# Weight split reuse: storing the hi/lo weight parts to DRAM at first use and loading them back later, with new look-ahead and buffer accounting

A Trainium2 kernel in Tile, reviewed for correctness before it was run.

## The reference

~~~python
import jax, jax.numpy as jnp
from jax import lax
import numpy as np
D_MODEL = 1024
BATCH = 1
SEQ = 2048
DEPTH = 1
MIX_WIDTH = D_MODEL
HGRN_WIDTH = MIX_WIDTH // 2
HGRN_HEADS = 4
HGRN_HEAD_DIM = HGRN_WIDTH // HGRN_HEADS
GLA_VAL = MIX_WIDTH - HGRN_WIDTH
GLA_HEADS = 4
GLA_KEY = GLA_VAL // 2
GLA_DK = GLA_KEY // GLA_HEADS
GLA_DV = GLA_VAL // GLA_HEADS
GLA_RANK = 16
GLA_GATE_NORM = 16.0
IN_SIZES = (HGRN_WIDTH, HGRN_WIDTH, HGRN_WIDTH, HGRN_WIDTH,
            GLA_KEY, GLA_KEY, GLA_VAL, GLA_VAL, GLA_RANK)
IN_DIM = sum(IN_SIZES)
CHUNK = 64
D_FF = 2816
CONV_W = 3
N_MOD = 6
EPS = 1e-6
kernel_name = "hybrid_hgrn2_gla_convffn_adaln"
def rms_norm(x, g):
    xf = x.astype(jnp.float32)
    y = xf * lax.rsqrt(jnp.mean(xf * xf, axis=-1, keepdims=True) + EPS)
    return (y * g.astype(jnp.float32)).astype(x.dtype)
def chunk_gated_linear_attention(q, k, v, log_a):
    B, S, H, DK = q.shape
    DV = v.shape[-1]
    N = S // CHUNK
    def to_chunks(t):
        return t.astype(jnp.float32).reshape(B, N, CHUNK, H, t.shape[-1]).transpose(0, 3, 1, 2, 4)
    q, k, v, g = to_chunks(q), to_chunks(k), to_chunks(v), to_chunks(log_a)
    b = jnp.cumsum(g, axis=3)
    b_last = b[:, :, :, -1:, :]
    ref = b[:, :, :, CHUNK // 2:CHUNK // 2 + 1, :]
    scores = jnp.einsum('bhncd,bhnsd->bhncs', q * jnp.exp(b - ref), k * jnp.exp(ref - b))
    causal = jnp.tril(jnp.ones((CHUNK, CHUNK), dtype=bool))
    scores = jnp.where(causal, scores, 0.0)
    o = jnp.einsum('bhncs,bhnse->bhnce', scores, v)
    u = jnp.einsum('bhncd,bhnce->nbhde', k * jnp.exp(b_last - b), v)
    decay = jnp.exp(b_last[:, :, :, 0, :]).transpose(2, 0, 1, 3)
    def step(state, inp):
        a_n, u_n = inp
        return a_n[..., None] * state + u_n, state
    s0 = jnp.zeros((B, H, DK, DV), jnp.float32)
    _, s_prev = lax.scan(step, s0, (decay, u))
    o = o + jnp.einsum('bhncd,nbhde->bhnce', q * jnp.exp(b), s_prev)
    return o.transpose(0, 2, 3, 1, 4).reshape(B, S, H, DV)
def gated_head_norm(o, gate, g):
    B, S = o.shape[:2]
    o = rms_norm(o, g).reshape(B, S, -1)
    return o * jax.nn.silu(gate.astype(jnp.float32))
def causal_dwconv(u, w, bias):
    S = u.shape[1]
    up = jnp.pad(u, ((0, 0), (CONV_W - 1, 0), (0, 0)))
    y = bias
    for j in range(CONV_W):
        y = y + up[:, j:j + S, :] * w[j]
    return y
def setup_inputs(seed: int = 0) -> dict:
    key = jax.random.key(seed)
    ks = jax.random.split(key, 20)
    f32 = jnp.float32
    nrm = lambda k, shape, s: jax.random.normal(k, shape, f32) * s
    L, D = DEPTH, D_MODEL
    return {
        "x": nrm(ks[0], (BATCH, SEQ, D), 1.0),
        "c": nrm(ks[1], (BATCH, D), 1.0),
        "ln1_g": 1.0 + nrm(ks[2], (L, D), 0.02),
        "ln2_g": 1.0 + nrm(ks[3], (L, D), 0.02),
        "w_ada": nrm(ks[4], (L, D, N_MOD * D), 0.5 * D ** -0.5),
        "b_ada": nrm(ks[5], (L, N_MOD * D), 0.01),
        "w_in": nrm(ks[6], (L, D, IN_DIM), D ** -0.5),
        "lb_params": nrm(ks[7], (L, HGRN_WIDTH), 0.1),
        "w_gk": nrm(ks[8], (L, GLA_RANK, GLA_KEY), GLA_RANK ** -0.5),
        "b_gk": nrm(ks[9], (L, GLA_KEY), 0.01),
        "gn_a": 1.0 + nrm(ks[10], (L, HGRN_HEAD_DIM), 0.02),
        "gn_b": 1.0 + nrm(ks[11], (L, GLA_DV), 0.02),
        "w_out": nrm(ks[12], (L, MIX_WIDTH, D), MIX_WIDTH ** -0.5),
        "w_up": nrm(ks[13], (L, D, 2 * D_FF), D ** -0.5),
        "conv_w": nrm(ks[14], (L, CONV_W, 2 * D_FF), CONV_W ** -0.5),
        "conv_b": nrm(ks[15], (L, 2 * D_FF), 0.01),
        "w_down": nrm(ks[16], (L, D_FF, D), D_FF ** -0.5),
        "lnf_g": 1.0 + nrm(ks[17], (D,), 0.02),
    }
def reference(x, c, ln1_g, ln2_g, w_ada, b_ada, w_in, lb_params, w_gk, b_gk,
              gn_a, gn_b, w_out, w_up, conv_w, conv_b, w_down, lnf_g):
    B, S, _ = x.shape
    split_idx = np.cumsum(IN_SIZES)[:-1].tolist()
    sm = jax.nn.softmax(lb_params.astype(jnp.float32), axis=0)
    lower_bounds = jnp.cumsum(sm, axis=0) - sm[0]
    cond = jax.nn.silu(c)
    for l in range(DEPTH):
        mod = jnp.einsum('bd,de->be', cond, w_ada[l]) + b_ada[l]
        sh1, sc1, gt1, sh2, sc2, gt2 = jnp.split(mod[:, None, :], N_MOD, axis=-1)
        h = rms_norm(x, ln1_g[l]) * (1.0 + sc1) + sh1
        p = jnp.einsum('bsd,de->bse', h, w_in[l])
        qa, fa, ia, ga, qb, kb, vb, gb, rb = jnp.split(p, split_idx, axis=-1)
        fa = fa.astype(jnp.float32)
        lb = lower_bounds[l]
        log_f = jnp.log(lb + (1.0 - lb) * jax.nn.sigmoid(fa))
        k_a = (1.0 - lb) * jax.nn.sigmoid(-fa)
        hs = (B, S, HGRN_HEADS, HGRN_HEAD_DIM)
        o_a = chunk_gated_linear_attention(qa.reshape(hs), k_a.reshape(hs), ia.reshape(hs), log_f.reshape(hs))
        o_a = gated_head_norm(o_a, ga, gn_a[l])
        gk = jnp.einsum('bsr,rk->bsk', rb.astype(jnp.float32), w_gk[l].astype(jnp.float32)) + b_gk[l]
        log_alpha = jax.nn.log_sigmoid(gk) / GLA_GATE_NORM
        ks_ = (B, S, GLA_HEADS, GLA_DK)
        q_b = qb.astype(jnp.float32) * GLA_DK ** -0.5
        o_b = chunk_gated_linear_attention(q_b.reshape(ks_), kb.reshape(ks_),
                                           vb.reshape(B, S, GLA_HEADS, GLA_DV), log_alpha.reshape(ks_))
        o_b = gated_head_norm(o_b, gb, gn_b[l])
        o = jnp.concatenate([o_a, o_b], axis=-1).astype(x.dtype)
        x = x + gt1 * jnp.einsum('bse,ed->bsd', o, w_out[l])
        h = rms_norm(x, ln2_g[l]) * (1.0 + sc2) + sh2
        u = jnp.einsum('bsd,df->bsf', h, w_up[l])
        u = causal_dwconv(u, conv_w[l], conv_b[l])
        a, v = jnp.split(u, 2, axis=-1)
        x = x + gt2 * jnp.einsum('bsf,fd->bsd', jax.nn.silu(a) * v, w_down[l])
    return rms_norm(x, lnf_g)
_first_inputs = setup_inputs
def setup_inputs(seed=0):
    import zlib
    import numpy as np
    out = dict(_first_inputs(seed))
    spreads = {}
    factors = {}
    for name, (base, spread) in spreads.items():
        noise = np.random.default_rng([zlib.crc32(name.encode()), seed]).standard_normal(out[name].shape)
        drawn = base * np.exp(spread * noise) if base else spread * noise
        out[name] = __import__('jax').numpy.asarray(drawn.astype(out[name].dtype))
    for name, factor in factors.items():
        out[name] = (out[name] * factor).astype(out[name].dtype)
    return out
_narrow_inputs = setup_inputs
def setup_inputs(seed=0):
    out = dict(_narrow_inputs(seed))
    wider = {'ln1_g': 7.15,
     'ln2_g': 11.0,
     'b_ada': 5.18,
     'b_gk': 12.0,
     'gn_a': 12.0,
     'gn_b': 12.0,
     'conv_b': 12.0,
     'lnf_g': 3.23}
    for name, times in wider.items():
        mean = out[name].mean()
        out[name] = (mean + times * (out[name] - mean)).astype(out[name].dtype)
    return out
_drawn_inputs = setup_inputs
def setup_inputs(seed=0):
    import zlib
    import numpy as np
    out = dict(_drawn_inputs(seed))
    spreads = {}
    factors = {'b_gk': 6.178}
    for name, (base, spread) in spreads.items():
        noise = np.random.default_rng([zlib.crc32(name.encode()), seed]).standard_normal(out[name].shape)
        drawn = base * np.exp(spread * noise) if base else spread * noise
        out[name] = __import__('jax').numpy.asarray(drawn.astype(out[name].dtype))
    for name, factor in factors.items():
        out[name] = (out[name] * factor).astype(out[name].dtype)
    return out
~~~

## The kernel before

This version passed the check below.

Parts that the change does not touch are left out, as marked.

~~~python
from collections import defaultdict
from contextlib import ExitStack
import concourse.bass as bass
import concourse.tile as tile
from concourse import mybir
from concourse.masks import make_identity
from concourse._compat import with_exitstack
F32 = mybir.dt.float32
F32R = mybir.dt.float32r
U8 = mybir.dt.uint8
AF = mybir.ActivationFunctionType
ALU = mybir.AluOpType
AX = mybir.AxisListType
ENG = mybir.EngineType
P = 128
S = 2048
D = 1024
KD = D // P
DFF = 2816
NF = DFF // P
T = 512
NT = T // P
NSUB = S // T
CH = 64
HC = CH // 2
RK = 16
GW = T + RK
LEAD = 96
WBUF = 1152
EPS = 1e-6
TINY = 2.0 ** -63
SET_SIGMOID, SET_LNEXP, SET_SILU = 2, 6, 18
FILL = 5
DOWN_ORDER = list(range(FILL, NF)) + list(range(FILL))
DOWN_PAIRS = (6, 5)
DOWN_AT = (0, 6)
W_LOAD, W_PREP = 4, 2
def in_names():
    n = [f"f{h}" for h in range(4)]
    n += ["q0"] + [f"ia{i}" for i in range(4)] + ["q1", "q2", "q3"]
    n += ["kb0", "qb0", "kb1", "qb1"]
    n += [f"vb{i}" for i in range(4)]
    n += [f"gb{i}" for i in range(4)]
    return n
def weight_names():
# ... lines 46 to 51 left out
def kernel_body(
    ctx: ExitStack,
    tc: tile.TileContext,
    x: bass.AP,
    xt_d: bass.AP,
# ... lines 57 to 66 left out
    wg: bass.AP,
    lbp: bass.AP,
    wgk: bass.AP,
    bgk: bass.AP,
    gna: bass.AP,
    gnb: bass.AP,
    cw: bass.AP,
    cb: bass.AP,
    lnf: bass.AP,
    out: bass.AP,
):
    nc = tc.nc
    act, vec, pool, pe, sp = nc.scalar, nc.vector, nc.gpsimd, nc.tensor, nc.sync
    WIDX = {n: i for i, n in enumerate(weight_names())}
    lead = ctx.enter_context(tc.tile_pool(name="lead", bufs=1))
    slots = ctx.enter_context(tc.tile_pool(name="slots", bufs=62))
    wsp = ctx.enter_context(tc.tile_pool(name="wsp", bufs=4))
    bigp = ctx.enter_context(tc.tile_pool(name="bigp", bufs=12))
    dram = ctx.enter_context(tc.tile_pool(name="dram", bufs=1, space=bass.MemoryType.DRAM))
    const = ctx.enter_context(tc.tile_pool(name="const", bufs=1))
    small = ctx.enter_context(tc.tile_pool(name="small", bufs=3))
    psp = ctx.enter_context(tc.tile_pool(name="psp", bufs=8, space=bass.MemoryType.PSUM))
    ctx.enter_context(
        tc.manual_schedule(engines={ENG.Activation, ENG.SP})
    )
    def slot(dt=F32):
        return slots.tile([P, T], dt, tag="s", name="s")
    def big():
        return bigp.tile([P, 2 * GW], F32, tag="big", name="big")
    def bank():
        return psp.tile([P, T], F32, tag="ps", name="ps")
    def tiny(n, tag):
        return small.tile([P, n], F32, tag=tag, name=tag)
    def table(i):
        act.add_instruction(
            mybir.InstLoadActFuncSet(
                name=nc.get_next_instruction_name(),
                act_func_set_id=i,
                engine=ENG.Activation,
            )
        )
    def split_into(hi, lo, src, hi_engine=None, lo_engine=None):
        if hi_engine is None:
            act.copy(hi, src)
        else:
            hi_engine.tensor_copy(hi, src)
        (lo_engine or vec).tensor_tensor(lo, src, hi.bitcast(F32), op=ALU.subtract)
    def cons(shape, name, dt=F32):
        return const.tile(shape, dt, name=name)
    lead.tile([P, LEAD], F32, name="lead")
# ... lines 117 to 132 left out
    maskf = slots.tile([P, P], F32, tag="s", name="maskf")
# ... lines 134 to 241 left out
    def ada1_direct(k):
        pt = bank()
        for n, raw in enumerate(ada1_raw.pop(k)):
            for r in range(2):
                for m in range(2):
                    c0 = (2 * r + m) * P
                    i = 2 * n + r
                    pe.matmul(
                        pt[:, m : m + 1],
                        lhsT=raw[:, c0 : c0 + P],
                        rhs=c_sb[:, i : i + 1],
                        start=(i == 0 and m == 0),
                        stop=(i == KD - 1 and m == 1),
                    )
        ada1_acc[k] = pt
    def ada1_end(k):
# ... lines 258 to 260 left out
        else:
            pt = bank()
            for m in range(2):
                pe.matmul(
                    pt[:, m : m + 1], lhsT=acc[:, m * P : (m + 1) * P], rhs=ones[:, 0:1], start=True, stop=True
                )
        vec.tensor_tensor(m1_sb[:, k], pt[:, 0:2], b1_sb[:, k], op=ALU.add)
        vec.scalar_tensor_tensor(
            gain[0][:, k : k + 1], m1_sb[:, k, 0:1], 1.0, g1_sb[:, k : k + 1], op0=ALU.add, op1=ALU.mult
        )
    def rstd_start(parts, n):
        v = tiny(n, f"rv{n}")
        r = tiny(n, f"rr{n}")
        vec.scalar_tensor_tensor(v, parts[:, 0], EPS, parts[:, 1], op0=ALU.add, op1=ALU.add)
        act.activation(r, v, AF.Ln)
        act.activation(r, r, AF.Exp, scale=-0.5)
        return v, r
    def rstd_end(v, r, n):
        t_ = tiny(n, f"rt{n}")
        vec.tensor_tensor(t_, r, r, op=ALU.mult)
        vec.tensor_tensor(t_, t_, v, op=ALU.mult)
        vec.tensor_scalar(t_, t_, -0.5, 1.5, op0=ALU.mult, op1=ALU.add)
        vec.tensor_tensor(r, r, t_, op=ALU.mult)
        return r
    def square_mean(src, dst, n):
        junk = slot()
        act.activation(junk[:, 0 : src.shape[-1]], src, AF.Square, scale=float(n) ** -0.5, accum_out=dst)
    steps = []
    side = defaultdict(list)
    inner = defaultdict(list)
    def add(names, mm, kind="early"):
        steps.append((names, mm, kind))
        return len(steps) - 1
    def at(i, fn):
        side[i].append(fn)
    halfway = defaultdict(list)
    due = []
    def at_half(i, fn):
        halfway[i].append(fn)
    def run_half():
        while due:
            due.pop(0)()
    def split_passes(a, b):
        return ((a[0], b[0]), (a[0], b[1]), (a[1], b[0]))
    def feature_mm(h, dst):
        def mm(w):
            pt = bank()
            n = 0
            for k in range(KD):
                if k == KD // 2:
                    run_half()
                for wv, hv in split_passes(w[0], h[k]):
# ... lines 313 to 315 left out
                    n += 1
            dst.append(pt)
        return mm
    def token_mm(lhs, i, n, banks):
        def mm(w):
            if i == 0:
                banks.extend(bank() for _ in range(NT))
            for tt in range(NT):
                for k2 in range(2):
                    k = 2 * i + k2
                    ps = split_passes(lhs[k], w[0])
                    for m, (hv, wv) in enumerate(ps):
                        pe.matmul(
                            banks[tt],
                            lhsT=hv[:, tt * P : (tt + 1) * P],
                            rhs=wv[:, k2 * T : (k2 + 1) * T],
                            start=(i == 0 and k2 == 0 and m == 0),
                            stop=(i == n - 1 and k2 == 1 and m == 2),
                        )
        return mm
    def norm_T(xn, sg, dst, k):
        norm_end(norm_turn(xn, k), sg, dst, k, vec)
    def norm_turn(xn, k):
# ... lines 339 to 342 left out
        return pt
    def norm_end(pt, sg, dst, k, hi_engine, between=None):
        hf = slot()
        shift = m1_sb[:, k, 1:2] if sg == 0 else shift2[:, k : k + 1]
# ... lines 347 to 392 left out
    def row_parts(acc):
# ... lines 394 to 396 left out
        return hi, lo
    def rstd_row(parts):
        n_ = parts[0].shape[-1]
        pt = bank()[:, 0:n_]
# ... lines 401 to 436 left out
    x1_d = [[dram.tile([P, D], F32, name=f"x1d{s}_{k}") for k in range(4)] for s in range(NSUB)]
    acts_d = [[dram.tile([P, D], F32, name=f"actd{i}_{f}") for f in range(NF)] for i in range(2)]
    T_d = [[[dram.tile([P, T], F32, name=f"td{i}_{t}_{p}") for p in range(NF // 2)] for t in range(4)] for i in range(2)]
    h12_d = [[dram.tile([P, T], F32, name=f"h12d{i}_{k}") for k in range(4)] for i in range(2)]
    def x1_of(s, j):
        return x1[s][j % 4][:, (j // 4) * T : (j // 4 + 1) * T]
    def resid_load(s):
        x1[s] = []
        for k in range(4):
# ... lines 446 to 464 left out
    class Unit:
        def __init__(self, sc, qscale, st, heads):
            self.sc, self.qscale, self.st, self.heads = sc, qscale, st, heads
        def stage_a(self):
# ... lines 469 to 582 left out
        def stage_d2(self):
# ... lines 584 to 596 left out
            self.sp = slots.tile([P, NT - 1, P], F32, tag="s", name="sprev")
# ... lines 598 to 675 left out
    def plan_A(s, hurry):
# ... lines 677 to 705 left out
        if first:
            targets = [pf[0], pf[1], pf[2], pf[3], pkb[0], pkb[1]]
            def start_mm(k):
                def mm(w):
                    if k == 0:
                        for t_ in targets:
                            t_.append(bank())
                    for j, t_ in enumerate(targets):
                        if j == (2 if k == 0 else 1):
                            mid(k)
                        for m, (wv, hv) in enumerate(split_passes(w[0], h[k])):
                            pe.matmul(
                                t_[0],
                                lhsT=wv[:, j * P : (j + 1) * P],
                                rhs=hv,
                                start=(k == 0 and m == 0),
                                stop=(k == KD - 1 and m == 2),
                            )
                return mm
            for k in range(KD):
                i = add([f"s{k}"], start_mm(k))
            for hd in range(4):
                tick[f"f{hd}"] = i
        else:
            for hd in range(4):
                tick[f"f{hd}"] = add([f"f{hd}"], feature_mm(h, pf[hd]))
        def section(name, banks, src=h):
            w4 = []
            wide = name == "ga"
            stride = GW if wide else T
            cuts = [(0, T // 2), (T // 2, GW)] if wide else [(0, T)]
            def token(tt):
                def mm(w):
                    w4.extend(w)
                    pts = [bank() for _ in cuts]
# ... lines 741 to 744 left out
                        for k2 in range(2):
                            for hv, wv in split_passes(src[2 * kp + k2], w4[kp]):
                                for pt, (c0, c1) in zip(pts, cuts):
                                    pe.matmul(
                                        pt[:, 0 : c1 - c0],
                                        lhsT=hv[:, tt * P : (tt + 1) * P],
                                        rhs=wv[:, k2 * stride + c0 : k2 * stride + c1],
                                        start=(m == 0),
                                        stop=(m == 23),
                                    )
                                m += 1
                    banks.append(pts if wide else pts[0])
                return mm
            for tt in range(NT):
                names = [f"{name}{i}" for i in range(4)] if tt == 0 else []
                tick[f"{name}{tt}"] = add(names, token(tt), "hold" if tt < NT - 1 else "late")
        section("ga", bga)
        for j in range(2):
            if not first:
                tick[f"kb{j}"] = add([f"kb{j}"], feature_mm(h, pkb[j]))
            tick[f"qb{j}"] = add([f"qb{j}"], feature_mm(h, pqb[j]))
        section("ia", bia)
        tick["q0"] = add(["q0"], feature_mm(h, pq[0]))
        section("vb", bvb)
        for hd in range(1, 4):
            tick[f"q{hd}"] = add([f"q{hd}"], feature_mm(h, pq[hd]))
        section("gb", bgb)
        pout = [[] for _ in range(KD)]
        wo = {}
        def part(j, ks):
            if 0 in ks:
                pout[j].append(bank())
            for k in ks:
                for m, (wv, hv) in enumerate(split_passes(wo[j], oT[k])):
                    pe.matmul(
                        pout[j][0],
                        lhsT=wv[:, k * P : (k + 1) * P],
                        rhs=hv,
                        start=(k == 0 and m == 0),
                        stop=(k == KD - 1 and m == 2),
                    )
            if KD - 1 in ks:
                del wo[j]
        def parts(js, ks):
            def mm(w):
                if 0 in ks:
                    wo.update(zip(js, w))
                for j in js:
                    part(j, ks)
            return mm
        add(["o0", "o1"], parts((0, 1), (0, 1)))
        add(["o2", "o3"], parts((2, 3), (0, 1)), "hold")
        add([], parts(range(4), (2, 3)), "hold")
        for j in range(4):
            tick[f"o{j}"] = add([], parts((j,), (4, 5, 6, 7)), "late" if j in (1, 2) else "hold")
        for j in range(4, KD):
            tick[f"o{j}"] = add([f"o{j}"], feature_mm(oT, pout[j]))
        end = len(steps)
        def evac_f(hd):
            pt = pf[hd].pop()
            if hd == 0:
                table(SET_SIGMOID)
            sg[hd], kk[hd] = slot(), slot()
            act.activation(sg[hd], pt, AF.Sigmoid)
            act.activation(kk[hd], pt, AF.Sigmoid, scale=-1.0)
            pool.tensor_scalar(kk[hd], kk[hd], omlb[:, hd : hd + 1], None, op0=ALU.mult)
            vec.tensor_scalar_max(sg[hd], sg[hd], TINY)
        for hd in range(4):
            at(tick[f"f{hd}"] + 1, lambda hd=hd: evac_f(hd))
        def evac_ga(tt):
            if tt == 0:
                gx["t"] = slot()[:, 0 : NT * 3 * RK].rearrange("p (t c r) -> p t c r", c=3, r=RK)
            t_ = slot()
            for n, pt in enumerate(bga[tt]):
                tn = t_[:, n * T // 2 : (n + 1) * T // 2]
                act.activation(tn, pt[:, 0 : T // 2], AF.Sigmoid)
                vec.tensor_tensor(tn, tn, pt[:, 0 : T // 2], op=ALU.mult)
            act.copy(gx["t"][:, tt, 1], pt[:, T // 2 : T // 2 + RK])
            tv = t_.rearrange("p (n t) -> p n t", t=P)
            pool.tensor_tensor(tv, tv, gna_sb.unsqueeze(1).broadcast_to([P, 4, P]), op=ALU.mult)
            ga.append(t_)
            bga[tt] = None
            if tt == NT - 1:
                table(SET_LNEXP)
        def evac_copy(banks, dst, tt):
            t_ = slot()
            act.copy(t_, banks[tt])
            dst.append(t_)
            banks[tt] = None
        graw = []
        for tt in range(NT):
            at(tick[f"ga{tt}"] + 1, lambda tt=tt: evac_ga(tt))
            at(tick[f"ia{tt}"] + 1, lambda tt=tt: evac_copy(bia, ia, tt))
            at(tick[f"vb{tt}"] + 1, lambda tt=tt: evac_copy(bvb, vb, tt))
            at(tick[f"gb{tt}"] + 1, lambda tt=tt: evac_copy(bgb, graw, tt))
        def gate_gb():
            table(SET_SIGMOID)
# ... lines 842 to 894 left out
        for j in range(2):
            at(tick["f3" if first else f"kb{j}"] + 1, lambda j=j: evac_kb(j))
            at(tick[f"qb{j}"] + 1, lambda j=j: evac_qb(j))
            at(t_r + 1 + j, lambda j=j: gk(j))
        at(t_r + 2, units[0].stage_a)
        at(t_r + 3, units[0].stage_b)
        at(t_r + 3, u0.stage_a)
        at(t_r + 4, u0.stage_b)
# ... lines 903 to 905 left out
        at(t_r + 7, u1.stage_c)
        i3 = tick["ia3"] + 1
        at(i3, units[1].stage_a)
        at(i3 + 1, units[1].stage_b)
        at(i3 + 2, units[2].stage_a)
        at(i3 + 3, units[2].stage_b)
        at(i3 + 4, units[3].stage_a)
        at(i3 + 5, units[3].stage_b)
        for i, u in enumerate(units):
            at(tick[f"q{i}"] + 1, lambda u=u, i=i: (take_q(u, pq[i]), u.stage_c()))
        v3 = tick["vb3"]
        D_ = [tick["q0"] + 2, v3 + 3, v3 + 4, v3 + 5]
        for i, u in enumerate(units):
            at(D_[i], u.stage_d)
            at_half(D_[i], u.stage_d2)
            at_half(D_[i] + 1, u.stage_e)
            at(D_[i] + 2, u.stage_f)
            at(D_[i] + 3, lambda u=u: u.stage_g(oT))
        for j, u in enumerate(gunits):
            at(v3 + 1 + j, u.stage_d)
            at_half(v3 + 1 + j, u.stage_d2)
            at(v3 + 2 + j, u.stage_e)
            at(v3 + 3 + j, lambda u=u: u.stage_f(gnb_sb))
        tg = tick["gb3"] + 1
        at(tg, gate_gb)
        at(tg, u0.stage_f2)
        at(tg + 1, lambda: u0.stage_g(oT))
        at(tg + 1, u1.stage_f2)
        at(tg + 2, lambda: u1.stage_g(oT))
        at(tick["q3"], lambda: resid_load(s))
        def out_evac(j):
            xt = x1_of(s, j)
            vec.scalar_tensor_tensor(xt, pout[j].pop(), gt[0][:, j : j + 1], xt, op0=ALU.mult, op1=ALU.add)
            nacc[s] = sq_add(nacc.get(s), xt, vec if j >= 6 and hurry else pool)
            if j >= 4:
                sp.dma_start(x1_d[s][j - 4], x1[s][j - 4][:, 0:D])
            if j == KD - 1:
                nacc[s] = row_parts(nacc[s])
        def norm2_rstd():
            rrow2[s] = rstd_row(nacc.pop(s))
        for j in range(KD):
            at(tick[f"o{j}"] + 1, lambda j=j: out_evac(j))
        if hurry:
            at(end, lambda: between.append(norm2_rstd))
        else:
            at(end + 1, norm2_rstd)
        return tick, end
    class hT_proxy:
        def __init__(self, s):
            self.s = s
        def __getitem__(self, k):
            return hT[self.s][k]
    cap = [None]
    between = []
    def names_before(i):
        return sum(len(steps[n][0]) for n in range(i))
    def plan_ffn(sg):
        s0, s1 = 2 * sg, 2 * sg + 1
        A = acts_d[sg]
        B = {n: [] for n in ("T1", "T2", "T3", "T4", "22", "12")}
        info = {"first": len(steps)}
        stores = []
        def flush():
            while stores:
                dst, src = stores.pop(0)
                sp.dma_start(dst, src)
        def taps(idx):
            return [cw_sb[:, idx, j : j + 1] for j in range(3)]
        fore = {}
        def conv_unit(f, m, pa, pv):
            res = []
            for idx, pt in ((f, pa), (NF + f, pv)):
                t_ = slot()
# ... lines 979 to 981 left out
                vec.scalar_tensor_tensor(t_[:, 2:T], pt[:, 0 : T - 2], w0, t_[:, 2:T], op0=ALU.mult, op1=ALU.add)
                hl = halo[:, idx, :]
                vec.scalar_tensor_tensor(t_[:, 0:1], hl[:, 1:2], w1, t_[:, 0:1], op0=ALU.mult, op1=ALU.add)
                vec.scalar_tensor_tensor(t_[:, 0:2], hl, w0, t_[:, 0:2], op0=ALU.mult, op1=ALU.add)
                vec.tensor_copy(hl, pt[:, T - 2 : T])
                res.append(t_)
            ta, tv = res
            act.activation(ta, ta, AF.Silu)
            vec.tensor_tensor(ta, ta, tv, op=ALU.mult)
# ... lines 991 to 993 left out
        def plain(f, m):
            def mm(w):
                flush()
                if m:
                    load_partner(f)
                    fore[f] = slot()
                    sp.dma_start(fore[f], A[f][:, 0:T])
                    for g in list(made):
                        diff_a(g)
                        diff_b(g)
# ... lines 1004 to 1043 left out
        def pair():
            return tuple(wsp.tile([P, WBUF], F32R, tag=f"w{c}", name=f"w{c}") for c in ("hi", "lo"))
# ... lines 1046 to 1054 left out
        def sum24(f):
            r24[f] = big()
            vec.tensor_tensor(r24[f][:, 0:T], r1.pop(f)[:, 0:T], ua[f][:, 0:T], op=ALU.subtract)
            vec.tensor_tensor(r24[f][:, T:D], ua.pop(f)[:, T:D], r24[f][:, 0:T], op=ALU.subtract)
        def hi_of(dst, f, src, n):
            dst[f] = pair()
            act.copy(dst[f][0][:, 0:n], src[f][:, 0:n])
        def lo_of(dst, f, src, n):
            hi, lo = dst[f]
            vec.tensor_tensor(lo[:, 0:n], src[f][:, 0:n], hi[:, 0:n].bitcast(F32), op=ALU.subtract)
# ... lines 1065 to 1164 left out
        def strassen(f, prev, nxt, nxt2, prev2):
# ... lines 1166 to 1194 left out
            def t3():
                P6(f)
                lo_of(w3, f, uv, D)
                del uv[f]
                if nxt is not None:
                    hi_of(w1_, nxt, r1, T)
                    lo_of(w1_, nxt, r1, T)
                if prev is not None:
                    c21(prev)
                    tap_act(prev, 1)
                else:
                    copy5(f)
            def t4():
                P3(f)
                flush()
                if prev is not None:
                    load_partner(prev)
                act.copy(ct[0, f][:, 2 + T : 2 + D], X[f])
                if prev is not None:
                    save_halo(prev, 1)
                    tap_vec(prev, 1)
                if nxt is not None:
                    hi_of(wA, nxt, ua, D)
                else:
                    for k in range(4):
                        B["12"].append(parts_of(back[k]))
                    back.clear()
            def t5():
                if nxt is not None:
                    P5(nxt)
                c12(f)
                if nxt is not None:
                    lo_of(wA, nxt, ua, D)
                    sum3(nxt)
                open_ct(f, 1)
            def t6():
                P7(f)
                if nxt is not None:
                    sum24(nxt)
                    copy5(nxt)
                tap_act(f, 0)
                save_halo(f, 0)
                if prev is not None:
                    gate(prev)
                if nxt2 is not None:
                    load_u(nxt2)
                if nxt is None:
                    w_split(cur[1] + 2)
            def s_cap():
                if nxt is None:
                    cap[0] = names_before(info["i1"] + FILL)
                    for k in range(4):
                        back.append(slot())
                        sp.dma_start(back[k], h12_d[sg][k])
                    w_dma(cur[1] + 3)
            def t0_():
                s_cap()
                t0()
            for fn in (t0_, t1, t2, t3, t4, t5, t6):
                add([], fn, "own")
        back = []
        def last_block(f):
            c22(f)
            tap_vec(f, 0)
            P4(f)
            silu(f)
            c21(f)
            tap_act(f, 1)
            save_halo(f, 1)
            tap_vec(f, 1)
# ... lines 1265 to 1271 left out
            h1T[s1].update({4 + k: B["22"][k] for k in range(4)})
            B.clear()
        SF = list(range(FILL, NF))
        i0 = len(steps)
        at(i0, lambda: cap.__setitem__(0, names_before(i0 + FILL)))
        at(i0, lambda: table(SET_SILU))
        for f in range(FILL):
# ... lines 1279 to 1286 left out
        at(i0 + 4, lambda: weights_first(SF[0]))
        for n, f in enumerate(SF):
            near = lambda d: SF[n + d] if 0 <= n + d < len(SF) else None
            strassen(f, near(-1), near(1), near(2), near(-2))
        add([], lambda: last_block(SF[-1]), "own")
        i1 = len(steps)
        for f in range(FILL):
            add([f"ua{f}", f"uv{f}"], plain(f, 1))
        SEQ = ("P1", "P2", "P5", "P6", "P3", "P7", "P4")
# ... lines 1296 to 1298 left out
        WA_OF = {"P1": ("11",), "P2": ("12",), "P5": ("21", "22"), "P6": ("11",), "P3": ("12",), "P7": ("11", "21"), "P4": ("22",)}
# ... lines 1300 to 1405 left out
        XM = {"P2": (0, 0), "P3": (1, 0), "P7": (1, 4), "P4": (0, 4)}
        split_last = sg == 1
        def unit(u):
            ci, p, jp = units[u]
            halves = split_last and ci == 1 and p == "P4"
            def mm(w):
                flush()
                if p in XM:
                    x_load(XM[p][0], jp + XM[p][1])
                if u + W_LOAD < len(units):
                    load_w(u + W_LOAD)
                if u + W_PREP < len(units):
                    prep_w(u + W_PREP)
                st = u // 4
                if jp == 1 and st + 2 < len(stages):
                    load_op(*stages[st + 2])
                if st + 1 < len(stages):
                    ci_, p_ = stages[st + 1]
                    n = DOWN_PAIRS[ci_]
                    for n_ in range(jp * n // 4, (jp + 1) * n // 4):
                        split_op(ci_, p_, n_)
                if p == "P1":
                    DX[jp] = bank()
                elif p == "P2":
                    DZ[jp] = bank()
                elif p == "P5":
                    DY[jp] = bank()
                pt = DZ[jp] if p == "P2" else DY[jp] if p in ("P5", "P3") else DX[jp]
                if halves:
                    return
                dproduct(u, pt, p in ("P1", "P2", "P5"))
                del wop[u]
                after(u)
                if jp == 3:
                    for k in range(DOWN_PAIRS[ci]):
                        del op[ci, p, k]
                if sg == 0 and u == len(units) - 4:
                    cap[0] = None
                    w_dma(cur[1] + 2)
                if sg == 0 and u == len(units) - 2:
                    w_split(cur[1] + 2)
            return mm
        whole = slice(0, T)
        def finish_parts(m, cols=whole):
            key = m, cols.start, cols.stop
            facc[key] = row_parts(facc[key])
        def finish(m, cols=whole):
            s = s0 + m
            r = rstd_row(facc.pop((m, cols.start, cols.stop)))
            for j in range(KD):
                t_ = xf[m, j][:, cols]
                vec.scalar_tensor_tensor(t_, t_, lnf_sb[:, j : j + 1], r, op0=ALU.mult, op1=ALU.mult)
                sp.dma_start(out[j * P : (j + 1) * P, s * T + cols.start : s * T + cols.stop], t_)
                if cols.stop == T:
                    del xf[m, j]
        at(i1 + 2, lambda: load_op(0, "P1"))
        at(i1 + 4, lambda: load_op(0, "P2"))
# ... lines 1463 to 1465 left out
        def last_diffs():
            flush()
            for g in list(made):
                diff_a(g)
                diff_b(g)
        i2 = len(steps)
        at(i2, last_diffs)
        at(i2, lambda: table(SET_LNEXP))
        n_u = len(units) - (4 if split_last else 0)
        for u in range(n_u):
            add([], unit(u), "unit")
        info["last"] = i2 + 28
        e_ = len(steps)
        if sg == 0:
            at(e_, lambda: finish_parts(1))
# ... lines 1481 to 1483 left out
        else:
            def half_unit(u, cols):
                prepare = unit(u)
                jp = units[u][2]
                def mm(w):
                    if cols.start == 0:
                        prepare(w)
# ... lines 1491 to 1515 left out
    def plan_ada(i0, i1):
        def one(j, k):
            if k == 0:
                ada_start(j)
            ada_tile(j, k)
        for n, (j, k) in enumerate(ada_seq):
            i = i0 + 2 * n if j == 2 else i1 + n - KD
            at(i - 1, lambda j=j, k=k: ada_load(j, k))
# ... lines 1524 to 1527 left out
    for sgi in range(2):
        s0, s1 = 2 * sgi, 2 * sgi + 1
        tick0, end0 = plan_A(s0, False)
        if sgi == 0:
            plan_ada(tick0["ga0"] + 1, end0 + 1)
        plan_norm1(s1, tick0["gb0"], tick0["gb3"] + 1)
        tick1, end1 = plan_A(s1, True)
        plan_norm2(s0, tick1["gb3"] + 1)
        info = plan_ffn(sgi)
        if sgi == 0:
            s2, i5 = s1 + 1, info["last"]
            at(info["i1"], lambda: norm1_loadT(s2))
            at(info["i1"] + 1, lambda: (norm1_sums(s2), xT.pop(s2)))
            at(info["i1"] + 2, lambda: norm1_parts(s2))
            at(i5 - 26, lambda: norm1_stats(s2))
            at(i5 + 21, lambda: norm1_loadT(s2))
            for n in range(4):
                at(i5 + 24 + n, lambda n=n: norm1_T(s2, (2 * n, 2 * n + 1)))
    seq = [n for names, _, _ in steps for n in names]
    raws, wsplit = {}, {}
    cur = [0, 0]
    RAW_AHEAD, SPLIT_AHEAD = 4, 2
    def w_dma(upto):
        while cur[0] < min(upto, len(seq) if cap[0] is None else cap[0]):
            i = cur[0]
            t_ = big()
            if seq[i][0] == "s":
                t_ = t_[:, 0 : 6 * P]
                sp.dma_start(t_, ws[int(seq[i][1:])])
            elif seq[i][:2] == "ga":
                sp.dma_start(t_, wg[int(seq[i][2:])])
            else:
                t_ = t_[:, 0:D]
                sp.dma_start(t_, wt[WIDX[seq[i]]])
            raws[i] = t_
            cur[0] += 1
    def w_split(upto):
        while cur[1] < min(upto, len(seq) if cap[0] is None else cap[0]):
            i = cur[1]
            w_dma(i + 1)
            hi, lo = (wsp.tile([P, WBUF], F32R, tag=f"w{c}", name=f"w{c}") for c in ("hi", "lo"))
            hi, lo = hi[:, 0 : 2 * GW], lo[:, 0 : 2 * GW]
            raw = raws.pop(i)
            n = raw.shape[-1]
            split_into(hi[:, 0:n], lo[:, 0:n], raw, lo_engine=pool if seq[i][0] == "s" else None)
            wsplit[i] = (hi, lo)
            cur[1] += 1
    act.activation(c_sb, c_sb, AF.Silu)
    table(SET_LNEXP)
    norm1_load(0)
    ada1_load(0)
    sp.dma_start(g1_sb, g1)
    sp.dma_start(b1_sb.rearrange("p k m -> p (k m)"), b_ada1)
    w_dma(1)
    for k in range(1, 3):
        ada1_load(k)
        w_dma(k + 1)
    ptr = 0
    with tc.manual_schedule(engines={ENG.Activation, ENG.DVE, ENG.PE, ENG.Pool, ENG.SP}):
        def scale_x(tt, hh, engine):
            t_, r = xn1[0][tt][hh], rstd0[:, tt : tt + 1]
            if engine is act:
                act.mul(t_, t_, r)
            else:
# ... lines 1592 to 1603 left out
        def mid(k):
            if k + 3 < KD:
                ada1_load(k + 3)
            w_dma(k + 4)
            w_split(k + 2)
            if k + 1 < KD:
                start_h(k + 1)
# ... lines 1611 to 1615 left out
        def keep_warm(n):
            pt = bank()
            for _ in range(n):
                pe.matmul(pt, lhsT=ident, rhs=resets, start=True, stop=True)
        keep_warm(6)
        norm1_squares(0)
        rstd0 = norm1_rstd(0)
        scale_x(0, 0, act)
        scale_x(1, 0, vec)
        scale_x(2, 0, vec)
        scale_x(3, 0, vec)
        ada1_direct(0)
        w_split(1)
        start_h(0)
        keep_warm(1)
        for k in range(KD):
            steps[k][1]([wsplit.pop(k)])
            ptr += 1
        del xn1[0]
    for i, (names, mm, kind) in enumerate(steps):
        if i < KD:
            continue
        if kind == "own":
            with tc.manual_schedule(engines={ENG.Activation, ENG.DVE, ENG.PE, ENG.Pool, ENG.SP}):
                mm()
            assert i not in side and i not in halfway
            continue
        if kind == "unit":
            for fn in side.pop(i, ()):
                fn()
            mm(None)
            continue
        w_split(ptr + len(names))
        w = [wsplit.pop(ptr + n) for n in range(len(names))]
        ptr += len(names)
        if kind == "early":
            w_split(ptr + 2)
        for fn in side.pop(i, ()):
            fn()
        w_dma(min(ptr + 4, cur[1] + 3))
        due.extend(halfway.pop(i, ()))
        mm(w)
        run_half()
        if kind == "late":
            w_split(ptr + 2)
    for fn in side.pop(len(steps), ()):
        fn()
    assert not side and not inner and not halfway
_OUT = (D, S)
def layouts(inputs):
    import numpy as np
    f = lambda n: np.asarray(inputs[n])
    w_in, w_out, w_up, w_down = f("w_in")[0], f("w_out")[0], f("w_up")[0], f("w_down")[0]
    def feat(w, c0):
        return w[:, c0 : c0 + P].reshape(KD, P, P).transpose(1, 0, 2).reshape(P, D)
    def tok(w, kp, c0):
        return w[2 * P * kp : 2 * P * (kp + 1), c0 : c0 + T].reshape(2, P, T).transpose(1, 0, 2).reshape(P, D)
    QA, FA, IA, GA, QB, KB, VB, GB, RB = 0, 512, 1024, 1536, 2048, 2304, 2560, 3072, 3584
    def one(n):
        if n[0] == "f":
            return feat(w_in, FA + P * int(n[1:]))
        if n[:2] == "qb":
            return feat(w_in, QB + P * int(n[2:]))
        if n[:2] == "kb":
            return feat(w_in, KB + P * int(n[2:]))
        if n[0] == "q":
            return feat(w_in, QA + P * int(n[1:]))
        if n[:2] in ("ia", "vb", "gb"):
            return tok(w_in, int(n[2:]), {"ia": IA, "vb": VB, "gb": GB}[n[:2]])
        if n[0] == "o":
            return feat(w_out, P * int(n[1:]))
        if n[:2] == "ua":
            return feat(w_up, P * int(n[2:]))
        return feat(w_up, DFF + P * int(n[2:]))
    wt = np.stack([one(n) for n in weight_names()])
    w_ada, b_ada = f("w_ada")[0], f("b_ada")[0].reshape(6, D)
# ... lines 1692 to 1695 left out
    arrays = {
# ... lines 1697 to 1713 left out
        "wgk": np.tile(f("w_gk")[0], (3, 1)),
# ... lines 1715 to 1722 left out
def kernel(**inputs):
# ... lines 1724 to 1727 left out
    args = [
        nc.dram_tensor(f"in_{n}", a.shape, mybir.dt.from_np(a.dtype), kind="ExternalInput").ap()
        for n, a in arrays.items()
    ]
    args.append(nc.dram_tensor("out", _OUT, F32, kind="ExternalOutput").ap())
# ... lines 1733 to 1737 left out
~~~

## The change

Each projection weight is split into a float32r hi and lo part every time a sequence block uses it. The change keeps the parts of the first split: they are stored to DRAM tiles (`ws_d`, `wp...`), and later uses load both parts by DMA, which takes the split work off the Activation and Vector engines. A `live` table with `last_use` steps tracks which weights hold one of the four `wsp` pairs, and `big_pairs` lets spare `big` buffers carry further pairs ahead of need. One slot is given up so that the `big` buffers can be slightly longer.

~~~diff
--- before.py
+++ after.py
@@ -26,8 +26,9 @@
 RK = 16
 GW = T + RK
 LEAD = 96
 WBUF = 1152
+BBUF = 1088
 EPS = 1e-6
 TINY = 2.0 ** -63
 SET_SIGMOID, SET_LNEXP, SET_SILU = 2, 6, 18
 FILL = 5
@@ -78,9 +79,9 @@
     nc = tc.nc
     act, vec, pool, pe, sp = nc.scalar, nc.vector, nc.gpsimd, nc.tensor, nc.sync
     WIDX = {n: i for i, n in enumerate(weight_names())}
     lead = ctx.enter_context(tc.tile_pool(name="lead", bufs=1))
-    slots = ctx.enter_context(tc.tile_pool(name="slots", bufs=62))
+    slots = ctx.enter_context(tc.tile_pool(name="slots", bufs=61))
     wsp = ctx.enter_context(tc.tile_pool(name="wsp", bufs=4))
     bigp = ctx.enter_context(tc.tile_pool(name="bigp", bufs=12))
     dram = ctx.enter_context(tc.tile_pool(name="dram", bufs=1, space=bass.MemoryType.DRAM))
     const = ctx.enter_context(tc.tile_pool(name="const", bufs=1))
@@ -90,10 +91,10 @@
         tc.manual_schedule(engines={ENG.Activation, ENG.SP})
     )
     def slot(dt=F32):
         return slots.tile([P, T], dt, tag="s", name="s")
-    def big():
-        return bigp.tile([P, 2 * GW], F32, tag="big", name="big")
+    def big(dt=F32):
+        return bigp.tile([P, BBUF], dt, tag="big", name="big")
     def bank():
         return psp.tile([P, T], F32, tag="ps", name="ps")
     def tiny(n, tag):
         return small.tile([P, n], F32, tag=tag, name=tag)
@@ -287,10 +288,14 @@
         act.activation(junk[:, 0 : src.shape[-1]], src, AF.Square, scale=float(n) ** -0.5, accum_out=dst)
     steps = []
     side = defaultdict(list)
     inner = defaultdict(list)
-    def add(names, mm, kind="early"):
+    last_use = {}
+    def add(names, mm, kind="early", last=0):
         steps.append((names, mm, kind))
+        n0 = sum(len(st[0]) for st in steps[:-1])
+        for n in range(len(names)):
+            last_use[n0 + n] = len(steps) - 1 + (last[n] if isinstance(last, tuple) else last)
         return len(steps) - 1
     def at(i, fn):
         side[i].append(fn)
     halfway = defaultdict(list)
@@ -756,9 +761,9 @@
                     banks.append(pts if wide else pts[0])
                 return mm
             for tt in range(NT):
                 names = [f"{name}{i}" for i in range(4)] if tt == 0 else []
-                tick[f"{name}{tt}"] = add(names, token(tt), "hold" if tt < NT - 1 else "late")
+                tick[f"{name}{tt}"] = add(names, token(tt), "hold" if tt < NT - 1 else "late", NT - 1)
         section("ga", bga)
         for j in range(2):
             if not first:
                 tick[f"kb{j}"] = add([f"kb{j}"], feature_mm(h, pkb[j]))
@@ -791,10 +796,10 @@
                     wo.update(zip(js, w))
                 for j in js:
                     part(j, ks)
             return mm
-        add(["o0", "o1"], parts((0, 1), (0, 1)))
-        add(["o2", "o3"], parts((2, 3), (0, 1)), "hold")
+        add(["o0", "o1"], parts((0, 1), (0, 1)), last=(3, 4))
+        add(["o2", "o3"], parts((2, 3), (0, 1)), "hold", last=(4, 5))
         add([], parts(range(4), (2, 3)), "hold")
         for j in range(4):
             tick[f"o{j}"] = add([], parts((j,), (4, 5, 6, 7)), "late" if j in (1, 2) else "hold")
         for j in range(4, KD):
@@ -931,9 +936,13 @@
         at(tg, u0.stage_f2)
         at(tg + 1, lambda: u0.stage_g(oT))
         at(tg + 1, u1.stage_f2)
         at(tg + 2, lambda: u1.stage_g(oT))
-        at(tick["q3"], lambda: resid_load(s))
+        at(tick["gb0"], lambda: resid_load(s))
+        at(tick["gb0"], lambda: big_pairs.__setitem__(0, 2))
+        if s:
+            at(base, lambda: big_pairs.__setitem__(0, 4))
+        at(end, lambda: big_pairs.__setitem__(0, 0))
         def out_evac(j):
             xt = x1_of(s, j)
             vec.scalar_tensor_tensor(xt, pout[j].pop(), gt[0][:, j : j + 1], xt, op0=ALU.mult, op1=ALU.add)
             nacc[s] = sq_add(nacc.get(s), xt, vec if j >= 6 and hurry else pool)
@@ -955,8 +964,9 @@
             self.s = s
         def __getitem__(self, k):
             return hT[self.s][k]
     cap = [None]
+    big_pairs = [0]
     between = []
     def names_before(i):
         return sum(len(steps[n][0]) for n in range(i))
     def plan_ffn(sg):
@@ -1238,16 +1248,17 @@
                     gate(prev)
                 if nxt2 is not None:
                     load_u(nxt2)
                 if nxt is None:
-                    w_split(cur[1] + 2)
+                    w_load()
             def s_cap():
                 if nxt is None:
                     cap[0] = names_before(info["i1"] + FILL)
+                    big_pairs[0] = 2
                     for k in range(4):
                         back.append(slot())
                         sp.dma_start(back[k], h12_d[sg][k])
-                    w_dma(cur[1] + 3)
+                    w_load(bigs_only=True)
             def t0_():
                 s_cap()
                 t0()
             for fn in (t0_, t1, t2, t3, t4, t5, t6):
@@ -1440,11 +1451,10 @@
                     for k in range(DOWN_PAIRS[ci]):
                         del op[ci, p, k]
                 if sg == 0 and u == len(units) - 4:
                     cap[0] = None
-                    w_dma(cur[1] + 2)
-                if sg == 0 and u == len(units) - 2:
-                    w_split(cur[1] + 2)
+                    big_pairs[0] = 4
+                    w_load(bigs_only=True)
             return mm
         whole = slice(0, T)
         def finish_parts(m, cols=whole):
             key = m, cols.start, cols.stop
@@ -1545,33 +1555,103 @@
                 at(i5 + 24 + n, lambda n=n: norm1_T(s2, (2 * n, 2 * n + 1)))
     seq = [n for names, _, _ in steps for n in names]
     raws, wsplit = {}, {}
     cur = [0, 0]
-    RAW_AHEAD, SPLIT_AHEAD = 4, 2
+    START = [f"f{h}" for h in range(4)] + ["kb0", "kb1"]
+    ws_d = [dram.tile([P, 6, D], F32, name=f"wsd{c}") for c in range(2)]
+    parts_d = {}
+    first_use = {}
+    for i, n in enumerate(seq):
+        first_use.setdefault(n, i)
+    again = set()
+    for i, n in enumerate(seq):
+        if n in START or first_use[n] != i:
+            again.add(n)
+    def part_of(n, c):
+        if n in START:
+            return ws_d[c][:, START.index(n)]
+        if (n, c) not in parts_d:
+            w = 2 * GW if n[:2] == "ga" else D
+            parts_d[n, c] = dram.tile([P, w], F32, name=f"wp{n}_{c}")
+        return parts_d[n, c]
+    def is_loaded(i):
+        return seq[i][0] != "s" and (seq[i] in START or first_use[seq[i]] != i)
+    live = {}
+    now = [0]
+    wstores = []
+    def w_flush():
+        for dst, src in wstores:
+            sp.dma_start(dst, src.bitcast(F32))
+        wstores.clear()
+    def limit():
+        return len(seq) if cap[0] is None else cap[0]
+    def w_used(step):
+        for i in [i for i in live if last_use[i] <= step]:
+            del live[i]
+    def w_load_one(i, bigs_only=False):
+        kinds = list(live.values())
+        if kinds.count("wsp") < 4 and not bigs_only:
+            live[i] = "wsp"
+            hl = [wsp.tile([P, WBUF], F32R, tag=f"w{c}", name=f"w{c}") for c in ("hi", "lo")]
+        elif kinds.count("big") < big_pairs[0]:
+            live[i] = "big"
+            hl = [big(F32R) for _ in range(2)]
+        else:
+            return False
+        res = []
+        for c, t_ in enumerate(hl):
+            src = part_of(seq[i], c)
+            t_ = t_[:, 0 : src.shape[-1]]
+            sp.dma_start(t_.bitcast(F32), src)
+            res.append(t_)
+        wsplit[i] = tuple(res)
+        return True
+    def w_load(bigs_only=False):
+        while cur[1] < limit() and is_loaded(cur[1]) and w_load_one(cur[1], bigs_only):
+            cur[1] += 1
+            cur[0] = max(cur[0], cur[1])
     def w_dma(upto):
-        while cur[0] < min(upto, len(seq) if cap[0] is None else cap[0]):
+        while cur[0] < min(upto, limit()):
             i = cur[0]
+            if is_loaded(i):
+                break
             t_ = big()
             if seq[i][0] == "s":
                 t_ = t_[:, 0 : 6 * P]
                 sp.dma_start(t_, ws[int(seq[i][1:])])
             elif seq[i][:2] == "ga":
+                t_ = t_[:, 0 : 2 * GW]
                 sp.dma_start(t_, wg[int(seq[i][2:])])
             else:
                 t_ = t_[:, 0:D]
                 sp.dma_start(t_, wt[WIDX[seq[i]]])
             raws[i] = t_
             cur[0] += 1
-    def w_split(upto):
-        while cur[1] < min(upto, len(seq) if cap[0] is None else cap[0]):
+    def w_split(upto, need=False):
+        while cur[1] < min(upto, limit()):
             i = cur[1]
+            if is_loaded(i):
+                if not w_load_one(i):
+                    assert not need, seq[i]
+                    return
+                cur[1] += 1
+                cur[0] = max(cur[0], cur[1])
+                continue
             w_dma(i + 1)
             hi, lo = (wsp.tile([P, WBUF], F32R, tag=f"w{c}", name=f"w{c}") for c in ("hi", "lo"))
-            hi, lo = hi[:, 0 : 2 * GW], lo[:, 0 : 2 * GW]
             raw = raws.pop(i)
             n = raw.shape[-1]
-            split_into(hi[:, 0:n], lo[:, 0:n], raw, lo_engine=pool if seq[i][0] == "s" else None)
+            hi, lo = hi[:, 0:n], lo[:, 0:n]
+            split_into(hi, lo, raw, lo_engine=pool if seq[i][0] == "s" else None)
+            live[i] = "wsp"
             wsplit[i] = (hi, lo)
+            if seq[i][0] == "s":
+                k = int(seq[i][1:])
+                for c, t_ in enumerate((hi, lo)):
+                    wstores.append((ws_d[c][:, :, k * P : (k + 1) * P], t_.rearrange("p (j c) -> p j c", c=P)))
+            elif seq[i] in again:
+                for c, t_ in enumerate((hi, lo)):
+                    wstores.append((part_of(seq[i], c), t_))
             cur[1] += 1
     act.activation(c_sb, c_sb, AF.Silu)
     table(SET_LNEXP)
     norm1_load(0)
@@ -1629,8 +1709,9 @@
         start_h(0)
         keep_warm(1)
         for k in range(KD):
             steps[k][1]([wsplit.pop(k)])
+            w_used(k)
             ptr += 1
         del xn1[0]
     for i, (names, mm, kind) in enumerate(steps):
         if i < KD:
@@ -1644,19 +1725,22 @@
             for fn in side.pop(i, ()):
                 fn()
             mm(None)
             continue
-        w_split(ptr + len(names))
+        w_split(ptr + len(names), True)
         w = [wsplit.pop(ptr + n) for n in range(len(names))]
         ptr += len(names)
         if kind == "early":
             w_split(ptr + 2)
         for fn in side.pop(i, ()):
             fn()
         w_dma(min(ptr + 4, cur[1] + 3))
+        w_flush()
         due.extend(halfway.pop(i, ()))
         mm(w)
         run_half()
+        w_used(i)
+        w_load()
         if kind == "late":
             w_split(ptr + 2)
     for fn in side.pop(len(steps), ()):
         fn()
~~~

## The check

The check is the build for the chip, then a run in the instruction-level simulator with its race detector on. The run must end, and the outputs must be finite and agree with the reference within bounds. The ways it can end:

A. it passes
B. a data race: two accesses to the same memory (SBUF, PSUM or DRAM) that nothing orders, a PSUM bank conflict among them
C. a semaphore race: a wait that different increments can meet, or an increment or clear that is not ordered with a wait and can change what the wait sees
D. deadlock or hang: instructions wait on each other for ever, whether the build finds the cycle, the simulator stops, or the run times out
E. NaN or inf turns up in an output or on the way
F. wrong values: finite, but they differ from the reference by more than the check allows
G. a read of memory that was never written or still holds another tile's data, or an access out of bounds
H. the build refuses the kernel: no space, an operand or instruction that the hardware rules do not allow, or a check of the builder such as low-precision accumulation
I. the chip stops the program with an error

## The review, before the run

**Space.** Slots go from 62 to 61, which frees 2048 bytes per partition. Twelve `big` tiles grow from 1056 to 1088 words, which costs 12 × 128 = 1536 bytes. It fits.

**Layout.** `ws_d[c][:, :, k*P:(k+1)*P]` takes the six 128-column blocks of `s{k}`. Reading `ws_d[c][:, j]` gives the [P, D] block that `feature_mm` expects. `START` has the order of `targets`. The `ga` parts are 2*GW wide on both sides. Safe.

**`last_use`.** With o0/o1 issued at step e, the last parts run at e+3 and e+4, matching `(3, 4)`. o2/o3 at e+1 end at e+5 and e+6, matching `(4, 5)`. Sections end NT-1 steps later. Safe.

**DRAM order.** The stores and loads use pool tiles, so Tile orders write before read. Stores of later weights are flushed by the step that uses them. No race seen.

**dtype.** SP cannot cast, and both DMA sides are F32, so the bytes of the rounded parts are kept. A residual doubt is whether the build accepts float32r matmul operands that a DMA wrote.

**`big` and `wsp` later on.** At `gb0` of block 1 the 4 `big` tiles of x1[0], up to 4 pairs, and the new x1[1] can exceed 12. The o weights can still finish on PE, so this looks like a wait. `w_load()` in the last `t6` may ask for 4 `wsp` pairs while Strassen pairs are held, also probably only a wait.

**Least trusted: the stores of the start weights.** `w_split` only appends to `wstores`. `w_flush()` is called solely in the main loop, and `if i < KD: continue` skips the first eight steps. The start loop runs `steps[k][1](...)` and `w_used(k)` with no flush, and neither `mid` nor `start_mm` has one.

- `wsp` has `bufs=4`. s0 to s3 take the four pairs; `mid(3)` calls `w_split(5)`, which writes hi of s4.
- A tile's release waits for all its accessors. The store of s0 is one, so hi(s4) cannot be written until that store has run.
- `live` drops s0 after step 0 and knows nothing of the pending store.
- SP is in manual order, so the store of s0 follows every SP DMA of the start and of step 8 up to `w_flush()`, among them the raw loads, `ada1_load(7)` in `mid(4)`, and the first `ada_load` from `plan_ada`.

Raw loads alone get through: s0–s7, ga0–ga3 and three more are 15 `big` tiles, against 12 plus the four that s0–s3 free. The 16th would still fit.

`ada1_load(7)` is the trouble. Its raws are four blocks of 128 wide, so almost surely `slot()` tiles of tag "s". Tiles of one tag are first written in code order. `start_h(4)` in `mid(3)` comes earlier in the code and takes "s" tiles for `hf` and the h parts.

In the start block every engine is in program order. Activation stands at the copy of s4 and Pool at its lo subtract. If `start_h(4)` needs either engine, the loop closes: hi(s4) waits for store(s0), which waits behind `ada1_load(7)`, which waits for h[4]'s slots, which wait behind hi(s4).

If `ada_load` uses slots, a second loop exists. `evac_f` at step 8 writes "s" tiles on Activation before it, and needs PE to finish s7.

The old code had no SP reader of `wsp` tiles, so this is new. The escape is that `start_h` uses only DVE and PE, and `ada_load` uses `big`. Both bodies are left out of the listing. A flush in `mid` would remove the hazard.

**Numerics.** Reloaded parts have identical bits, so no drift.

Chances: A 0.21, B 0.02, C 0.01, D 0.63, E 0.01, F 0.02, G 0.02, H 0.07, I 0.01.

Forecast: D

## The result

The version deadlocked.

~~~text
DeadlockException: Deadlock detected!
Tile whi_625 (needed by I-627, InstTensorCopy from kernel.py::111) is waiting for a slot of tag 'whi' (without tag= or offset=, a tile's tag is its name) of pool 'wsp' (bufs=4); all of that tag's slots are held by whi_396, whi_450, whi_507, whi_567.
If the tiles on a line above must be live at the same time, raise bufs= for their tag or give some of them another tag.
  line 1817, in kernel: with tile.TileContext(nc) as tc:
~~~

## The repair

A later version passed the same check. Against the failing version:

~~~diff
--- before.py
+++ after.py
@@ -1679,18 +1679,19 @@
             ada1_end(k)
             first, rest = ((0, 1), (2, 3)) if k == 0 else ((1, 2), (3,))
             norm_end(pt, 0, hT[0], k, None, lambda: start_sums(k + 1, first))
             start_sums(k + 2, (0,))
             start_sums(k + 1, rest)
         def mid(k):
             if k + 3 < KD:
                 ada1_load(k + 3)
             w_dma(k + 4)
+            w_flush()
             w_split(k + 2)
             if k + 1 < KD:
                 start_h(k + 1)
             if k < 2:
                 for tt in (2 * k, 2 * k + 1):
                     scale_x(tt, 1, act)
             if k == 6:
                 load_rest()
         def keep_warm(n):
~~~

## Why

**The fault.** In the new `w_split`, each start weight leaves its two stores in a Python list: `wstores.append((ws_d[c][:, :, k * P : (k + 1) * P], ...))`. Nothing is issued until `w_flush()` runs. In the failing version that call stands only in the main loop, below `if i < KD: continue`. The eight start steps run in their own loop, and neither that loop nor `mid` flushes.

**The count.** `w_split(1)` takes the pair for s0. Then `mid(0)`, `mid(1)` and `mid(2)` call `w_split(2)`, `w_split(3)` and `w_split(4)`, which take s1, s2 and s3. That fills `wsp`, whose `bufs=4`. `mid(3)` calls `w_split(5)`, which needs a fifth `whi` for s4.

By code order `mid(7)` has split ga0. Step 8 then calls `w_split(ptr + len(names), True)`, which is `w_split(12, True)` and splits ga1 to ga3. Only after that does it reach `w_flush()`. So twelve pairs are split before the first store is issued.

**The message.** It names `whi_625`, waiting with four `whi` tiles holding the tag. Line 111 of the new file is `act.copy(hi, src)` in `split_into`: the listing puts it at 110, and `BBUF` adds one line. A first `whi` slot frees only when the store of s0 has run, and the stores of s1 to s7 follow it in the same flush. By the count, the waiter is the fifth tile, the hi part of s4.

**The order.** The copy of s4, in `mid(3)`, comes first in the code. The store that frees its slot comes later, in step 8. Activation keeps program order, so everything on it after `mid(3)` stands behind the copy. SP keeps program order too, so the store stands behind every SP transfer of the start and of step 8 up to `w_flush()`. The copy waits for the store. The store waits for any earlier SP transfer that needs work queued behind the copy.

**The closing link.** The message does not name it. A likely one: the repair's context shows `norm_end(pt, 0, hT[0], k, None, ...)` above `mid`, most likely inside `start_h`, and a `hi_engine` of `None` given to `split_into` means `act.copy`. The hi part of h[4] would then be written on Activation behind the copy of s4, and the lo part after it. If `ada1_load(7)` in `mid(4)` fills tiles of tag "s", it must follow those first writes. The rest of `norm_end`, `ada1_load`, `ada_load` and `load_rest` are not printed, so this link is not settled. The raw loads alone fit: 15 `big` tiles against 12 slots plus the four freed by s0 to s3.

**The repair.** One line, `w_flush()` in `mid` before `w_split(k + 2)`. `mid(0)` now issues the stores of s0, `mid(1)` those of s1, and so on to s7 in `mid(7)`. When `mid(3)` asks for the fifth pair, the store of s0 is three trips earlier in the code. In step 8, ga1 to ga3 reuse the slots of s5 to s7, whose stores are already issued. This cures the order; it does not hide it from the build.

The repair touches nothing else, so `last_use`, `big_pairs`, `w_load`, `BBUF` and the 61 slots did not have to change. The message's hint to raise `bufs=` does not suit here. Twelve pairs would add 8 × 2 × 4608 = 73,728 bytes per partition. `slots`, `wsp` and `bigp` already take 214,016, so the sum passes the 224 KiB that the Trainium skill's SBUF page gives (not run).

## On a chip

The build stops with `DeadlockException`, so no program reaches a chip. If Activation and SP waited on each other on a chip, the run would hang; the Trainium skill's page "Debugging Trainium Hangs" names an unsatisfiable set of waits as one cause of hangs. No run on a chip is shown.

## The review in hindsight

The forecast was D, and the cause is the one the review named. The deciding step was to ask where the stores are issued and not only where they are recorded: "`w_flush()` is called solely in the main loop, and `if i < KD: continue` skips the first eight steps." It then counted the four pairs s0 to s3 against `bufs=4`, and saw that the store had become an accessor that a slot's release must wait for. It also named the remedy, a flush in `mid`.

Its closing link, through `ada1_load(7)` and `start_h(4)`, was given as likely and its escapes were listed. The repair's context weakens one of them, "`start_h` uses only DVE and PE", because `norm_end` receives `None` as its engine. That line was not printed at review time. Whether `ada1_load` uses "s" tiles remains open.

One count could have gone further. It stopped at the fifth pair, while `w_split(ptr + len(names), True)` in step 8 also stands above `w_flush()`, so twelve pairs come before the first store. This would not have changed the letter.

## What to carry to other kernels

When a change adds a reader to a pooled tile, such as a store to DRAM, that reader also has to run before the slot is free. If the store is queued in a list, find every place that drains the list and count how many tiles of the tag are written before the first drain; here it was twelve against four. On engines kept in program order, issue the releasing transfer in the code before the write that needs the slot. Check prologue loops separately, since a drain in the main loop does not cover them.
